# Encoder layer with three mixing branches, memory attention and feed-forward network

A Trainium2 kernel in Tile, and a series of changes to it. Each change is traced through the code, then its result is given.

The kernel writes its work as Python lists of steps. Each step takes prepared weight tiles, runs matmuls into PSUM tiles from `PB()` or `PT()`, and evacuates them on the scalar or vector engine. Beside the steps stand streams of small stages, such as row norms, transposes and operand forming, which `breathe`, `fill` and `until` issue between matmuls by an estimated clock per engine. Large operands live in 40 slots of tag "s" and small ones in 11 slots of tag "u", and a slot passes on when every access of its tile is finished. Most large products split their operands into a high and a low part and sum three matmuls, with intermediate results passing through DRAM scratch tensors. Data dependences recorded on the tiles supply the semaphores.

## The inputs

The reference program's inputs, by name, type and shape:

~~~text
x_prompt: float32 [1, 1024, 1024]
x_sample: float32 [1, 64, 1024]
cache_sb_k: float32 [1, 1, 256, 8, 128]
cache_sb_v: float32 [1, 1, 256, 8, 128]
cache_mem_k: float32 [1, 1, 256, 4, 256]
cache_mem_v: float32 [1, 1, 256, 4, 256]
mem_prompt: float32 [1, 256, 1024]
g_pre_mix: float32 [1, 1024]
w_in: float32 [1, 1024, 9216]
b_gate: float32 [1, 3072]
ln_sg_g: float32 [1, 1024]
ln_sg_b: float32 [1, 1024]
w_spatial: float32 [1, 4, 128, 128]
b_spatial: float32 [1, 4, 128]
g_mem: float32 [1, 1024]
w_mem_kv: float32 [1, 1024, 2048]
w_branch: float32 [1, 3, 1024, 1024]
w_out: float32 [1, 1024, 1024]
g_post_mix: float32 [1, 1024]
g_pre_ffn: float32 [1, 1024]
w_ffn_in: float32 [1, 1024, 5632]
w_ffn_out: float32 [1, 2816, 1024]
g_post_ffn: float32 [1, 1024]
~~~

## The kernel

This version passes the check below. Parts that the changes do not touch are left out, as marked.

~~~python
import math
from contextlib import ExitStack
import concourse.bass as bass
import concourse.tile as tile
from concourse import mybir
from concourse.masks import make_identity
from concourse._compat import with_exitstack
F32 = mybir.dt.float32
F32R = mybir.dt.float32r
AF = mybir.ActivationFunctionType
ALU = mybir.AluOpType
AX = mybir.AxisListType
P = 128
T = 1088
HT = 544
D = 1024
D_FF = 2816
EPS = 1e-6
PAST = 256
VD_GAP = 6
VD_LAG = 4
NSLOT = 40
NSMALL = 11
SUBS = {"a": (0, 288), "b": (288, 256)}
JCOL = [0, 128, 288, 416, 256]
OUT_GROUPS = [("a", 0, 288, [0, 1, 4]), ("b", 0, 128, [2]), ("b", 128, 128, [3])]
FORM_FROM = [1, 6, 0]
SB_LAG = 3
DVE_BIAS = 0
G_BIAS = 1
PE_COL = 0.000417
LA_FIRST = 2
O_GAP = 1
O_FIRST = 43
OT = 24
SB_GAP = 3
CR_EARLY = 1
CR_NEXT = 3
LA_OUT = 6
AH_FROM = 11
LA_MEM = 2
LA_WIN = 2
LA_F1 = 2
FIRST = ("a", "b")
LA_FIN = 2
LA_END = 4
RA_END = 4
LA_LAST = 10
LAST_K = 6
FS_GATE = [2, 9]
LA_BR = 4
BACKLOG = 3
BACKLOG_ATT = 1000
BACKLOG_MEM = 6
BACKLOG_OUT = 10
BACKLOG_END = 4
X_AHEAD = 4
AHEAD = 4
COST = {"pe": (0.0, 0.0), "act": (0.1, 0.00084), "dve": (0.07, 0.00105), "pool": (0.2, 0.0022)}
class Engine:
    def __init__(self, clocks, name, engine):
        self.clocks, self.name, self.engine = clocks, name, engine
# ... lines 63 to 73 left out
class Clocks:
    LATENCY = 0.15
    def __init__(self):
        self.t = {e: 0.0 for e in ("pe", "act", "dve", "pool", "sync", "bus")}
        self.wrote, self.read = {}, {}
    def account(self, e, op, outs, ins):
# ... lines 80 to 111 left out
        for x in outs:
            self.wrote[x.tensor.name] = (end, e)
    def at(self, *tiles):
        return max([self.wrote.get(x.tensor.name, (0,))[0] for x in tiles], default=0) + self.LATENCY
    def done(self, x):
        k = x.tensor.name
        return max(self.wrote.get(k, (0,))[0], self.read.get(k, (0,))[0])
# ... lines 119 to 134 left out
):
# ... lines 136 to 139 left out
    keep = ctx.enter_context(tc.tile_pool(name="keep", bufs=1))
    sm = ctx.enter_context(tc.tile_pool(name="sm", bufs=4))
    arena = ctx.enter_context(tc.tile_pool(name="arena", bufs=1))
    ps = ctx.enter_context(tc.tile_pool(name="ps", bufs=2, space=bass.MemoryType.PSUM))
    dram = ctx.enter_context(tc.tile_pool(name="dram", bufs=1, space=bass.MemoryType.DRAM))
    cnt = [0]
    def nm(s):
        cnt[0] += 1
        return f"{s}_{cnt[0]}"
    def A(shape, dt=F32, s="a"):
        return arena.tile(shape, dt, tag="s", name=nm(s), bufs=NSLOT)
    def U(shape, dt=F32, s="u"):
        return arena.tile(shape, dt, tag="u", name=nm(s), bufs=NSMALL)
    banks = {"b": [], "t": []}
    def PB():
        t = ps.tile([P, 1024], F32, tag="b", name=nm("pb"), bufs=3)
        banks["b"] = banks["b"][-2:] + [t]
        return t
    def PT():
        t = ps.tile([P, 512], F32, tag="t", name=nm("pt"), bufs=2)
        banks["t"] = banks["t"][-1:] + [t]
        return t
    def psum_free(tag, n=1):
        h = banks[tag]
        return clocks.done(h[n - 1]) if len(h) == (3 if tag == "b" else 2) else 0
    def dtile(shape, s):
        return dram.tile(shape, F32, tag=s, name=s)
    def f32(ap):
        return ap.bitcast(F32)
    def f32r(ap):
        return ap.bitcast(F32R)
    def load(dst, src):
        nc.sync.dma_start(dst, src)
    def store(dst, src):
        nc.sync.dma_start(dst, src)
    def act(out, in_, f=AF.Copy, **kw):
        nc.scalar.activation(out, in_, f, **kw)
    def sub(out, a, b):
        nc.vector.tensor_tensor(out, a, b, op=ALU.subtract)
    def add(out, a, b):
        nc.vector.tensor_tensor(out, a, b, op=ALU.add)
    def mul(out, a, b):
        nc.vector.tensor_tensor(out, a, b, op=ALU.mult)
    def lighter(src, n, cost_dve):
        t = at(src)
        return max(clock["dve"], t) + cost_dve < max(clock["act"], t) + 0.1 + 0.00084 * n
    def split(src, hi, lo):
        n = math.prod(list(src.shape)[1:])
        if src.space == bass.MemoryType.SB and lighter(src, n, DVE_BIAS + 0.07 + 0.00057 * n):
            nc.vector.tensor_copy(hi, src)
        else:
            act(hi, src)
        sub(lo, src, f32(hi))
    def mm3(out, wh, wl, xh, xl, start, stop):
        nc.tensor.matmul(out, lhsT=wh, rhs=xh, start=start, stop=False)
        nc.tensor.matmul(out, lhsT=wh, rhs=xl, start=False, stop=False)
        nc.tensor.matmul(out, lhsT=wl, rhs=xh, start=False, stop=stop)
    def tp(out, in_):
        n = in_.shape[0]
        nc.tensor.transpose(out, in_, ident[:n, :n])
    ident = keep.tile([P, P], F32, tag="ident", name="ident")
    make_identity(tc.nc, ident)
    mhalf = keep.tile([P, 1], F32, tag="mhalf", name="mhalf")
    nc.vector.memset(mhalf, -0.5)
    cols = keep.tile([P, 80], F32, tag="cols", name="cols")
# ... lines 205 to 207 left out
    vlast = keep.tile([P, 8, 9], F32, tag="vlast", name="vlast")
    ones1 = keep.tile([P, 1], F32, tag="ones1", name="ones1")
# ... lines 210 to 230 left out
    BACK = [BACKLOG_MEM]
    def later(n, fn, src=()):
        due.append((max([clock[e] for e in ("pe", "act", "dve")]) + 2.5 * n if n else at(*src), fn))
    def tick(all_=False):
        t = max(clock[e] for e in ("pe", "act", "dve"))
        i = 0
        while i < len(due):
            if all_ or due[i][0] <= t:
                due.pop(i)[1]()
            else:
                i += 1
    def stream(*stages):
        st = list(stages)
        streams.append(st)
        return st
    def background(gen, gap, gate=lambda: True):
        last = [clock["pe"]]
        def do():
# ... lines 249 to 262 left out
    def ready(t):
# ... lines 264 to 278 left out
        return now[1] if now else best and best[1]
    def breathe():
        tick()
        while clock["dve"] < clock["pe"] + BACK[0] and clock["act"] < clock["pe"] + BACK[0]:
            st = ready(0)
            if st is None:
                break
            go(st)
    def fill(t):
        while clock["pe"] < t - 0.2:
            st = ready(t - 0.2)
            if st is None:
                break
            go(st)
    def until(cond):
        while not cond():
            st = ready(float("inf"))
            if st is None:
                assert due
                tick(True)
            else:
                go(st)
# ... lines 301 to 307 left out
    CAP = [1 << 20]
    RA = [3]
    LA = [2]
    def get_raw(i):
        return raw_t[i]
    def get_wop(i):
# ... lines 314 to 322 left out
    def raws_ahead():
        while nraw[0] < len(raws) and first_wop[nraw[0]] <= nwop[0] + RA[0]:
            raw_t[nraw[0]] = raws[nraw[0]]()
            nraw[0] += 1
    def ahead(n):
        for _ in range(n):
            raws_ahead()
            wop_t[nwop[0]] = wops[nwop[0]]()
            for r in [r for r in raw_t if last_wop[r] == nwop[0]]:
                del raw_t[r]
            nwop[0] += 1
    def get_wop0():
        for _ in range(2):
            raw_t[nraw[0]] = raws[nraw[0]]()
            nraw[0] += 1
    first_wop, last_wop = {}, {}
    def wop(fn, *rs):
        wops.append(fn)
        for r in rs:
            first_wop.setdefault(r, len(wops) - 1)
            last_wop[r] = len(wops) - 1
        return len(wops) - 1
    pos = [0]
    def run(n):
        for _ in range(n):
            ws, fn = steps[pos[0]]
            pos[0] += 1
            tiles = [get_wop(w) for w in ws]
            fn(tiles)
            for w in ws:
                wop_t.pop(w, None)
    def raw_load(srcs, nk):
        def f():
            r = A([P, nk, 256], F32, "raw")
            w = 256 // len(srcs)
            for i, s in enumerate(srcs):
                load(r[:, :, i * w:(i + 1) * w], s.rearrange("(k p) m -> p k m", p=P))
            return r
        raws.append(f)
        return len(raws) - 1
# ... lines 363 to 366 left out
    X = {}
# ... lines 368 to 370 left out
    PCOL = {"a": (224, 512), "b": (512, 768), "ab": (224, 768)}
    TCOL = {"a": (0, 288), "b": (288, 544), "ab": (0, 544)}
    def strassen_unit(halves, consume, phases=("ab",)):
# ... lines 374 to 376 left out
        def blk(i):
            r = get_raw(r0 if i in ("11", "21") else r1)
            return r[:, :, :P] if i[0] == "1" else r[:, :, P:]
        def mk(name):
            def f():
                if name[0] == "A":
                    return wsplit(blk(name[1:]))
                s = st
                if name == "S2":
                    s["S1"], s["S2"] = U([P, 4, P]), U([P, 4, P])
                    add(s["S1"], blk("21"), blk("22"))
                    sub(s["S2"], s["S1"], blk("11"))
                elif name == "S3":
                    s["S3"] = U([P, 4, P])
                    sub(s["S3"], blk("11"), blk("21"))
                elif name == "S4":
                    s["S4"] = U([P, 4, P])
                    sub(s["S4"], blk("12"), s["S2"])
                return wsplit(s[name])
            return wop(f, *{"A11": [r0], "A12": [r1], "S2": [r0, r1], "S3": [r0], "S1": [], "S4": [r1],
                            "A22": [r1]}[name])
        def products(subs):
            lo_, hi_ = TCOL[subs]
            pl, ph = PCOL[subs]
            v = {}
            def product(w, xname, post):
                def f(tiles):
                    wt = tiles[0] if tiles else st.pop("w" + w)
                    if not tiles:
                        if not st.get("n"):
                            st["n"] = []
                            raws_ahead()
                        ahead(len(st["n"]) in (2, 4, 5, 6))
                        st["n"].append(w)
                    if subs != phases[-1]:
                        st["w" + w] = wt
                    fill(psum_free("b"))
                    pt = PB()
                    for s in subs:
                        c0, c1 = PCOL[s]
                        until(lambda: READY.get((xname, s), 0) >= SUBS[s][1])
                        xh, xl = X[xname, s]
                        fill(at(wt, xh, xl))
                        for k in range(4):
                            mm3(pt[:, c0:c1], wt[:, 0, k, :], wt[:, 1, k, :], xh[:, k, :], xl[:, k, :], k == 0, k == 3)
                        if s != subs[-1]:
                            breathe()
                    post(pt[:, pl:ph])
                    breathe()
                steps.append(([mk(w)] if subs == phases[0] else [], f))
            def C(m, t):
                return st["c"][m][:, t * HT + lo_:t * HT + hi_]
            def u():
                return U([P, HT])[:, lo_:hi_]
# ... lines 431 to 447 left out
            def p3(pt):
                add(C(0, 1), pt, v["U4"])
# ... lines 450 to 463 left out
    CHUNKS = [(0, "a"), (0, "b"), (1, "a"), (1, "b")]
# ... lines 465 to 467 left out
    def conv_pair(parts, xf, halves, evac, post=None, pre=None, kept=None, first=True, last=True):
        rs = [raw_load(srcs, nk) for srcs, nk in parts] if first else []
        def mk(i, m):
            nk = parts[i][1]
            def f():
                return wsplit(get_raw(rs[i])[:, :, m * P:(m + 1) * P], nk)
            return wop(f, rs[i])
        for m in range(2):
            ws = [mk(i, m) for i in range(len(parts))] if first else []
            K = sum(nk for _, nk in parts)
            def f(tiles, m=m, K=K):
                if not first:
                    tiles = kept[m]
                    ahead(AH_OUT[0] < 0)
                    AH_OUT[0] -= 1
                if kept is not None:
                    kept[m] = None if last else tiles
                if pre:
                    pre(m)
                for hi, chunks in enumerate(halves):
                    fill(psum_free("b"))
                    pt = PB()
                    for (t, s, out) in chunks:
                        k = 0
                        for i, (_, nk) in enumerate(parts):
                            for kk in range(nk):
                                xh, xl = xf(k, t, s)
                                if kk == 0:
                                    fill(at(tiles[i], xh, xl))
                                mm3(out(pt), tiles[i][:, 0, kk, :], tiles[i][:, 1, kk, :], xh, xl,
                                    k == 0, k == K - 1)
                                k += 1
                            if i < len(parts) - 1 or (t, s) != chunks[-1][:2]:
                                breathe()
                    evac(m, hi, pt)
                    breathe()
                    if post:
                        post(m, hi)
            steps.append((ws, f))
    def cols_of(a, b):
        return lambda pt: pt[:, a:b]
    HALVES = [[(t, s, cols_of(*PCOL[s])) for s in "ab"] for t in range(2)]
# ... lines 510 to 523 left out
    def nrows(i):
        return P if i < 8 else 64
# ... lines 526 to 530 left out
    def rstd_of(ss, n):
        r = sm.tile([P, 1], F32, tag="rstd", name=nm("rstd"), bufs=12)[:ss.shape[0]]
        nc.vector.tensor_scalar(r, ss, 1.0 / n, EPS, op0=ALU.mult, op1=ALU.add)
        nc.gpsimd.tensor_tensor(r, r, mhalf[:ss.shape[0]], op=ALU.pow)
        return r
    def rms_stage(x, d, junk=None):
        def sq():
            xx = d["x"] = x()
            n = xx.shape[0]
            d["j"] = junk()[:n] if junk else xx
            ss = sm.tile([P, 1], F32, tag="ss1", name=nm("ss1"))[:n]
            act(d["j"] if junk else A([P, D], F32, "junk")[:n], xx, AF.Square, accum_out=ss)
            d["r"] = rstd_of(ss, D)
        return ("act", lambda: at(x()), sq)
    def scale_stage(get):
        def need():
            d = get()
            return None if d is None else at(d["r"])
        def sc():
            d = get()
            x, o = d["x"], d.pop("j")
            if lighter(x, D, 0.07 + 0.00057 * D):
                nc.vector.tensor_scalar(o, x, d["r"], None, op0=ALU.mult)
            else:
                act(o, x, scale=d["r"])
            d["x"] = o
            d["scaled"] = True
        return ("act", need, sc)
    def tr4(d):
        src = d["x"]
        n = src.shape[0]
        for h in range(2):
            pt = PT().rearrange("p (k q) -> p k q", k=4)
            for k in range(4):
                tp(pt[:, k, :n], src[:, (4 * h + k) * P:(4 * h + k + 1) * P])
            yield slice(4 * h, 4 * h + 4), pt[:, :, :n]
        d.clear()
    def gain(out, src, g):
        n = src.shape[2]
        t = at(src)
        if max(clock["dve"], t) + 0.07 + 0.0042 * n < max(clock["act"], t) + 4 * (0.1 + 0.00084 * n) + G_BIAS:
            mul(out, src, g.unsqueeze(2).to_broadcast([P, 4, n]))
        else:
            for k in range(4):
                act(out[:, k], src[:, k], scale=g[:, k:k + 1])
    def padd(out, a, b):
        nc.gpsimd.tensor_tensor(out, a, b, op=ALU.add)
    def psub(out, a, b):
        nc.gpsimd.tensor_tensor(out, a, b, op=ALU.subtract)
    READY = {}
    def form_stages(j, get, gcol, gate=lambda: True):
        s = "a" if j in (0, 1, 4) else "b"
        c = JCOL[j] - SUBS[s][0]
        n = P if j < 4 else 32
        d = {}
        def put(name, src):
            if (name, s) not in READY:
                x_alloc(name, s)
            hi, lo = X[name, s]
            split(src, hi[:, :, c:c + n], lo[:, :, c:c + n])
            READY[name, s] = READY.get((name, s), 0) + n
        def tile_ready(i):
            def need():
                x = get(i)
                return None if x is None or "scaled" not in x or not gate() else max(at(x["x"]), psum_free("t"))
            return need
# ... lines 597 to 613 left out
        def v():
            b0, b1 = d["b0"], d["b1"]
            return b0[:, :4], b0[:, 4:], b1[:, :4], b1[:, 4:]
        def f3():
            b11, b21, b12, b22 = v()
            sub(b11, b12, b11)
            t2 = d["t2"] = U([P, 4, n], F32, "t2")
            sub(t2, b22, b11)
            put("T2", t2)
        def f4():
            b11, b21, b12, b22 = v()
            psub(b12, b22, b12)
            sub(b21, b21, d.pop("t2"))
            put("T1", b11)
        def f5():
            b11, b21, b12, b22 = v()
            put("T3", b12)
        def f6():
            b11, b21, b12, b22 = v()
            put("B22", b22)
        def f7():
            put("T4", v()[1])
        def from_b(rank, fn):
            return ("dve", lambda: at(d["b1"]), fn, rank)
        i0 = 2 * j if j < 4 else 8
        return [scale_stage(lambda: get(i0)), ("pe", tile_ready(i0), f0), ("dve", lambda: at(d["b0"]), f1)] + \
            ([scale_stage(lambda: get(2 * j + 1)), ("pe", tile_ready(2 * j + 1), f2)] if j < 4 else []) + \
            [from_b(k + 1, fn) for k, fn in enumerate((f3, f4, f5, f6, f7))]
    MH = {}
    def memkv_pair(h, kv):
        col = kv * D + h * 256
        parts = [([w_mem_kv[0, kh * 512:(kh + 1) * 512, col:col + 256]], 4) for kh in range(2)]
        st = {}
        def evac(m, hi, pt):
            if m == 0:
                st["t"] = U([P, 2, 256], F32, "mkT")
            act(st["t"][:, m, :], pt[:, :256])
            if m == 1:
                stream(("pe", lambda: max(at(st["t"]), psum_free("t")), fin))
        def fin():
            t = st["t"]
            pt = PT().rearrange("p (m d) -> p m d", m=2)
            for m in range(2):
                for dt in range(2):
                    tp(pt[:, m, dt * P:(dt + 1) * P], t[:, dt, m * P:(m + 1) * P])
            o = U([P, 2, 256], F32, "mko")
            nc.vector.tensor_copy(o, pt)
            dst = mem_v_prompt if kv else mem_k_prompt
            hl = A([P, 2, 2, 256], F32R, "mhl")
            split(o if kv else t, hl[:, 0], hl[:, 1])
            def put():
                store(dst[0, 0, :, h, :].rearrange("(m p) d -> p m d", p=P), o)
                store((memv if kv else memk)[h], f32(hl).rearrange("p s m d -> p (s m d)"))
            later(0, put, (o, hl))
        conv_pair(parts, lambda k, t, s: (MH["h"][k // 4][:, k % 4, :], MH["l"][k // 4][:, k % 4, :]),
                  [[(0, "a", cols_of(0, 256))]], evac)
    for h in range(4):
        for kv in range(2):
            memkv_pair(h, kv)
    n_mem = len(steps)
    def win_halves(col):
        return [[w_in[0, kh * 512:(kh + 1) * 512, col:col + 256]] for kh in range(2)]
    def rows_out(dst, f=None):
        def g(p):
            def consume(c):
                for m in range(2):
                    if f is not None:
                        act(c[m], c[m], f)
                for m in range(2):
                    later(0, lambda m=m: store(dst[2 * p + m], c[m]), [c[m]])
            return consume
        return g
    def split_out(dst, c):
        hi = A([P, T], F32R, "rowh")
        act(hi, c)
        sub(c, c, f32(hi))
        later(0, lambda: store(dst[0], f32(hi)), [hi])
        later(0, lambda: store(dst[1], c), [c])
    def q_out(dst):
        def g(p):
            def consume(c):
# ... lines 695 to 698 left out
    def gates_out(p):
# ... lines 700 to 705 left out
        return consume
    def transposed(c, fin):
        o = A([P, 9, P], F32, "tm")
        def grp(q):
            def g():
                pt = PT()
# ... lines 712 to 725 left out
    def k_out(p):
        def consume(c):
            for m in range(2):
                h = 2 * p + m
                def fin(o, h=h, m=m):
                    tm_store(sb_k_prompt, sb_k_sample, h, o)
                    split_out(kT[h], c[m])
                transposed(c[m], fin)
        return consume
    def v_out(p):
        def consume(c):
            for m in range(2):
                h = 2 * p + m
                act(vlast[:, h, :8], c[m][:, :1024].rearrange("p (j q) -> p j q", j=8)[:, :, P - 1])
                act(vlast[:, h, 8:], c[m][:, T - 1:])
                def fin(o, h=h):
                    tm_store(sb_v_prompt, sb_v_sample, h, o)
                    store(vtS[h][1:].rearrange("(j p) d -> p j d", p=P), o[:, :8, :])
                    store(vsS[h, 257:], o[64:, 8, :])
# ... lines 745 to 757 left out
    VD = {"at": 0, "n": 0, "stored": 0}
    def v_diff(h):
# ... lines 760 to 771 left out
        def sp():
# ... lines 773 to 776 left out
            later(0, lambda: store(vS[h][0], f32(hi).rearrange("p j d -> p (j d)")), [hi])
            def put():
                store(v8S[h], b[64:, 8, :])
                store(vS[h][1], a[:, :8, :].rearrange("p j d -> p (j d)"))
                VD["stored"] += 1
# ... lines 782 to 785 left out
    def vg_out(p):
        def consume(c):
            for m in range(2):
                ct = 2 * p + m
                act(c[m], c[m], AF.Gelu_apprx_tanh)
                def fin(o, ct=ct):
                    store(vgS[:8, :, ct * P:(ct + 1) * P].rearrange("t p d -> p t d"), o[:, :8, :])
                    store(vgS[8, :64, ct * P:(ct + 1) * P], o[64:, 8, :])
                transposed(c[m], fin)
        return consume
    COL = {n: i * D for i, n in enumerate(["q", "k", "v", "u", "sv", "mq", "g"])}
# ... lines 797 to 801 left out
    BR = [2, 1, 0]
    M = {}
    def load_o(b, t, s, gate=lambda: True):
        o0, n = SUBS[s]
        a = t * HT + o0
        for kh in range(2):
            d = {}
            def ld(kh=kh, d=d):
                r = d["r"] = A([P, 4, n], F32, "oraw")
                load(r, osc[b][kh * 4:kh * 4 + 4, :, a:a + n].rearrange("k p n -> p k n"))
            def sp(kh=kh, d=d):
                name = f"B{kh + 1}{t + 1}"
                x_alloc(name, s)
                split(d.pop("r"), *X[name, s])
                READY["o", b, t, s, kh] = True
            def ld2(kh=kh):
                pair = []
                for i in range(2):
# ... lines 820 to 828 left out
    O_READY = {}
    XR = {}
# ... lines 831 to 840 left out
    def branch_pair(bi, b, p):
        parts = [([w_branch[0, b, kh * 512:(kh + 1) * 512, p * 256:p * 256 + 256]], 4) for kh in range(2)]
        def pre(m):
            g = M["g"] = A([P, T], F32, "grow")
            load(g, gsc[b * 8 + 2 * p + m])
        def evac(m, t, pt):
            c = 2 * p + m
            src = pt[:, 224:768]
            if t == 0 and bi == 0:
                M["acc"][c] = A([P, T], F32, "acc")
            dst = M["acc"][c][:, t * HT:(t + 1) * HT]
            g = M["g"][:, t * HT:(t + 1) * HT]
            if bi == 0:
                mul(dst, src, g)
            else:
                mul(g, src, g)
                add(dst, dst, g)
# ... lines 858 to 873 left out
    n_branch = len(steps) - n_mem - n_win
    def post_stages(i, cols_y, rst, res_load, d, gate):
        n = nrows(i)
        def ld():
# ... lines 878 to 888 left out
        return [("sync", lambda: 0 if gate() else None, ld),
                ("pe", lambda: max(at(d["x"], rst(), *d["y"][1]), psum_free("t")) if rst() is not None else None, tr)]
    def tiles_of(js):
        return [8 for j in js if j == 4] + [2 * j + t for t in range(2) for j in js if j < 4]
    def tile_cols(Y, i, c, pad_n=2):
# ... lines 894 to 900 left out
        return lambda m: pad[:, m, :], [pad]
    def row_stats(tiles, sq, c, R):
        v = {}
        def cols_():
# ... lines 905 to 914 left out
    def row_rms(tiles, v):
        r = sm.tile([P, 5], F32, tag="rst5", name=nm("rst5"))
        t = PT()
        for n, i in enumerate(tiles):
            nc.tensor.matmul(t[:nrows(i), n:n + 1], lhsT=v[i], rhs=ones1, start=True, stop=True)
        k = sum(i == 8 for i in tiles)
        for rows, a, b in ((64, 0, k), (P, k, len(tiles))):
            if b > a:
                nc.vector.tensor_scalar(r[:rows, a:b], t[:rows, a:b], 1.0 / D, EPS, op0=ALU.mult, op1=ALU.add)
                nc.gpsimd.tensor_tensor(r[:rows, a:b], r[:rows, a:b], mhalf[:rows].to_broadcast([rows, b - a]),
                                        op=ALU.pow)
        return {i: r[:nrows(i), n:n + 1] for n, i in enumerate(tiles)}
    def mix_tail(js, Y, sq, c, grp):
        H, R = {}, {}
        tiles = tiles_of(js)
        row_stats(tiles, sq, c, R)
        done = [0]
        for n, i in enumerate(tiles):
            d = {}
            st = post_stages(i, lambda i=i: tile_cols(Y, i, c), lambda i=i: R.get(i),
                             lambda i=i: load_tile(i, x_prompt[0], x_sample[0], "xres"), d,
                             lambda n=n: n < done[0] + AHEAD)
            def keep_x2(i=i, d=d):
                def put(o=d["o"]):
                    r = 0
                    for t0, n in tile_rows(i):
                        store(x2sc[t0:t0 + n], o[r:r + n])
                        r += n
                later(0, put, [d["o"]])
            h = {}
            e1, n1, a = rms_stage(lambda d=d: d["o"], h, lambda d=d: d["x"])
            def sq_(a=a, k=keep_x2, d=d, h=h, i=i):
                k()
                a()
                d.clear()
                H[i] = h
                done[0] += 1
            stream(*st, (e1, n1, sq_))
        for j in js:
            stream(*form_stages(j, lambda i, pop=False: H.pop(i) if pop else H.get(i), c_gffn,
                                lambda: pos[0] >= n_out_last + FORM_FROM[grp]))
    AH_OUT = [AH_FROM]
    WOUT = [{} for _ in range(4)]
    def out_pair(s, c, n, js, p):
        grp = [g[3] for g in OUT_GROUPS].index(js)
        kw = {"kept": WOUT[p], "first": grp == 0, "last": grp == len(OUT_GROUPS) - 1}
        def post(m, hi):
            if p == 3 and m == 1 and s not in [g[0] for g in OUT_GROUPS[grp + 1:]]:
                for k2 in range(4):
                    del XR[s, k2]
        kw["post"] = post
        parts = [([w_out[0, kh * 512:(kh + 1) * 512, p * 256:p * 256 + 256]], 4) for kh in range(2)]
        AU = U if n == 128 else A
        def evac(m_, hi, pt):
            m = 2 * p + m_
            if m == 0:
                M["Y"] = []
                M["sq"] = A([P, 2, n], F32, "ysum")
            if m % 2 == 0:
                M["Y"].append(AU([P, 2, 2, n], F32, "yT"))
            src = pt.rearrange("p (t c) -> p t c", t=2)[:, :, :n] if n > 128 else \
                pt[:, :2 * n].rearrange("p (t c) -> p t c", t=2)
            act(M["Y"][m // 2][:, m % 2], src, scale=c_gpm[:, m:m + 1])
            if m == 0:
                act(M["sq"], src, AF.Square)
            else:
                q = A([P, 2, n], F32, "ysq")
                act(q, src, AF.Square)
                (add if m == 7 else padd)(M["sq"], M["sq"], q)
            if m == 7:
                mix_tail(js, M["Y"], M["sq"], SUBS[s][0] + c, grp)
        if n > 128:
            def xf(k, t, s_):
                hi, lo = XR[s, k // 2]
                return hi[:, k % 2, t, c:c + n], lo[:, k % 2, t, c:c + n]
            conv_pair(parts, xf, [[(t, s, cols_of(512 * t, 512 * t + n)) for t in range(2)]], evac, **kw)
        else:
            def xf(k, t, s_):
                hi, lo = XR[s, k // 2]
                return hi[:, k % 2, :, c:c + n], lo[:, k % 2, :, c:c + n]
            conv_pair(parts, xf, [[(0, s, lambda pt: pt[:, :2 * n].rearrange("p (t c) -> p t c", t=2))]], evac, **kw)
# ... lines 996 to 1001 left out
    STORED, ROW = set(), {}
    def forms(f, x):
        k = f % 11
        def put(names):
            for n, src in names:
                store(fS[n][k], src)
                STORED.add((n, k))
# ... lines 1009 to 1041 left out
    NK = 11
    FO = {}
# ... lines 1044 to 1063 left out
        def f():
            if (h, k) not in FO:
                FO[h, k] = A([P, 2, 512], F32, "fw")
            load(FO[h, k][:, m], w_ffn_out[0, (h * NK + k) * P:(h * NK + k + 1) * P, m * 512:(m + 1) * 512])
            return FO[h, k][:, m]
# ... lines 1069 to 1071 left out
        def f():
            until(lambda: (name, k) in STORED)
            x = U([P, 512], F32, "fa")
            load(x, fS[name][k])
            return x
# ... lines 1077 to 1084 left out
    FORM = {"p1": "A11", "p2": "A12", "p3": "S4", "p5": "S1", "p6": "S2", "p7": "S3", "p4": "A22"}
    FSTEPS = [(name, k) for name in FORM for k in range(NK)]
    NEW = {"p1": (0, 0), "p2": (1, 0), "p3": (1, 1)}
    PLACE = {"p1": (0, 0), "p2": (1, 0), "p3": (1, 1), "p5": (0, 1), "p6": (1, 1), "p7": (0, 0), "p4": (1, 0)}
# ... lines 1089 to 1098 left out
    SUMS = {}
# ... lines 1100 to 1115 left out
    SAMPLE = {"p1": (0, True, True), "p2": (1, True, True), "p3": (1, True, False), "p5": (0, False, True)}
# ... lines 1117 to 1152 left out
    SQ, RES = {}, {}
    def square(j, m, src):
        n = src.shape[0]
        ss = sm.tile([P, 1], F32, tag="ssf", name=nm("ssf"), bufs=18)[:n]
        act(U([P, 512], F32, "junk")[:n], src, AF.Square, accum_out=ss)
        SQ.setdefault(j, {})[m] = (ss, src)
        if len(SQ[j]) == 2:
# ... lines 1160 to 1163 left out
            def ld():
                x = RES[j] = A([P, D], F32, "x2r")[:n_]
                load(x, x2sc[j * P:j * P + n_])
            def put(m):
                src = SQ[j][m][1]
                x = RES[j][:, m * 512:(m + 1) * 512]
                nc.vector.scalar_tensor_tensor(x, src, SQ[j]["r"], x, op0=ALU.mult, op1=ALU.add)
# ... lines 1171 to 1184 left out
    def pair(pt):
        return pt.rearrange("p (i n) -> p i n", i=2)
# ... lines 1187 to 1221 left out
    def fout_step(name, k):
        ws = fout_ops(name, k)
        def f(tiles):
            w, a = tiles
            if name == "p6" and k == 0:
                FO["g"] = A([P, D], F32, "gpf")
                load(FO["g"], g_post_ffn.to_broadcast([P, D]))
            for jp in range(2):
                if k == 0:
                    fill(psum_free("b"))
                    FO["pt", jp] = PB()
                pt = FO["pt", jp]
                fill(at(w, a))
                fout_mm(pt, a, w, jp, (2 * jp, 2 * jp + 1), k)
                if k == NK - 1:
                    fout_post(name, jp, pt)
                breathe()
            if name in SAMPLE:
                until(lambda: ("s", SAMPLE[name][0]) in FO)
                fout_sample(name, w, k)
        steps.append((ws, f))
    def fout_last():
        kept = []
        def first(k, ws):
            def f(tiles):
                w, a = tiles
                if k == 0:
                    LA[0] = LA_LAST
                if k >= LAST_K:
                    kept.append((w, a))
                    return
                for jp in range(2):
                    if k == 0:
                        fill(psum_free("b"))
                        FO["pt", jp] = PB()
                    fill(at(w, a))
                    fout_mm(FO["pt", jp], a, w, jp, (2 * jp, 2 * jp + 1), k)
                    breathe()
            steps.append((ws, f))
        def rest(j):
            def f(tiles):
                pt = FO["pt", j // 2]
                for k, (w, a) in enumerate(kept):
                    fout_mm(pt, a, w, j // 2, (j,), LAST_K + k)
                last_tile(j, pt)
                breathe()
# ... lines 1268 to 1279 left out
    CR = {}
    def cross_load(h):
        s = CR[h] = {}
        s["k"], s["v"] = A([P, 2, 2, 256], F32, "kv"), A([P, 2, 2, 256], F32, "kv")
        cc = s["cc"] = A([P, 2, 2, 256], F32, "cc")
        s["q"] = [(A([P, T], F32, "mqh"), A([P, T], F32, "mql")) for _ in range(2)]
        load(cc[:, 0], cache_mem_k[0, 0, :, h, :].rearrange("(m p) d -> p m d", p=P))
        load(s["k"].rearrange("p s m d -> p (s m d)"), memk[h])
        for dt in range(2):
            for i in range(2):
                load(s["q"][dt][i], mqT[2 * h + dt][i])
        load(s["v"].rearrange("p s m d -> p (s m d)"), memv[h])
        load(cc[:, 1], cache_mem_v[0, 0, :, h, :].rearrange("(m p) d -> p m d", p=P))
        s["q"] = [(f32r(a), f32r(b)) for a, b in s["q"]]
        s["k"], s["v"] = f32r(s["k"]), f32r(s["v"])
    def cross_prep(h):
        s = CR[h]
        t = PT().rearrange("p (d m) -> p d m", d=2)
        for dt in range(2):
            for m in range(2):
                tp(t[:, dt, m * P:(m + 1) * P], s["cc"][:, 0, m, dt * P:(dt + 1) * P])
        s["c"] = A([P, 2, 2, 256], F32R, "chl")
        split(t, s["c"][:, 0], s["c"][:, 1])
        s["left"] = 3
    def cross_all():
        scale = 256 ** -0.5
        es, pts, sums = {}, {}, {}
        def sc(h, g):
            s = CR[h]
            nt = 4 if g < 2 else 1
            kk = s["k"] if g < 2 else s["c"]
            z = (PB() if g < 2 else PT())[:, :nt * 256].rearrange("p (t m) -> p t m", t=nt)
            for ti in range(nt):
                a = (g * 4 + ti) * P if g < 2 else T - P
                for dt in range(2):
                    qh, ql = s["q"][dt]
                    mm3(z[:, ti, :], qh[:, a:a + P], ql[:, a:a + P], kk[:, 0, dt, :], kk[:, 1, dt, :], dt == 0, dt == 1)
            mx = sm.tile([P, 4], F32, tag="mx", name=nm("mx"))
            sume = sm.tile([P, 4], F32, tag="sume", name=nm("sume"))
            e = A([P, 4, 256], F32, "e")
            nc.vector.tensor_reduce(mx[:, :nt], z, axis=AX.X, op=ALU.max)
            nc.vector.tensor_scalar(mx[:, :nt], mx[:, :nt], -scale, None, op0=ALU.mult)
            for ti in range(nt):
                act(e[:, ti, :], z[:, ti, :], AF.Exp, bias=mx[:, ti:ti + 1], scale=scale,
                    accum_out=sume[:, ti:ti + 1])
            es[h, g], sums[h, g] = e, sume
# ... lines 1326 to 1348 left out
        def pv(h, g):
# ... lines 1350 to 1372 left out
            last = s["left"] == 0
            def put():
                for i, x in enumerate((f32(hi), lo)):
                    store(osm[i][2 * h:2 * h + 2, :, c0:c0 + n].rearrange("r p n -> p r n"), x)
                if last and h == 3:
                    O_READY[2] = 0
# ... lines 1379 to 1402 left out
    SG = {}
# ... lines 1404 to 1431 left out
    def sg_norm():
        done = [0]
        for i in range(9):
# ... lines 1435 to 1439 left out
            def stats(i=i, n=n, d=d):
                v = d["v"]
                st = sm.tile([P, 2, 6], F32, tag="bnst", name=nm("bnst"))
                mv = d["mv"] = sm.tile([P, 2], F32, tag="bnmv", name=nm("bnmv"))[:n]
# ... lines 1444 to 1447 left out
            def norm(i=i, d=d):
                v, mv = d["v"], d["mv"]
                nc.vector.tensor_scalar(v, v, mv[:, 0:1], d["r"], op0=ALU.subtract, op1=ALU.mult)
            def put(i=i, n=n, d=d):
                store(vgS[i][:n], d["v"])
                done[0] += 1
                if i < 8:
                    d.clear()
# ... lines 1456 to 1471 left out
    def sg_spatial():
        done = [0]
        for ct in range(8):
            g = ct // 2
            sl = slice(ct * P, (ct + 1) * P)
            d = {}
            def ld(ct=ct, sl=sl, d=d):
                v, u = d["v"], d["u"] = A([P, 9, P], F32, "vct"), A([P, T], F32, "urow")
                load(v[:, :8, :], vgS[:8, :, sl].rearrange("t p d -> p t d"))
                load(v[:64, 8, :], vgS[8, :64, sl])
                load(u, uT[ct])
            def mix(ct=ct, g=g, d=d):
# ... lines 1484 to 1494 left out
                nc.vector.scalar_tensor_tensor(o[:, 1024:], zs[:, :64], gc, SG["bias"][:, ct, :64],
                                               op0=ALU.mult, op1=ALU.add)
            def gate(d=d):
                mul(d["v"], d["v"], d["u"])
            def put(ct=ct, d=d):
                store(osc[1][ct], d["v"])
                d.clear()
                done[0] += 1
                if ct == 7:
                    SG.clear()
                    O_READY[1] = 0
# ... lines 1506 to 1508 left out
    SB = {}
# ... lines 1510 to 1539 left out
    BATCH = [[(0, 0), (2, 128), (1, 512)], [(3, 0), (8, 512)], [(4, 0)], [(5, 0)], [(6, 0)], [(7, 0)]]
    def length(i):
        return 320 if i == 8 else (i + 1) * P
# ... lines 1543 to 1557 left out
    def sb_all():
# ... lines 1559 to 1561 left out
        def z(h, b):
# ... lines 1563 to 1566 left out
            L = sum(length(i) for i, _ in BATCH[b])
# ... lines 1568 to 1582 left out
        def scan(h, b):
            pr = As[h, b]
            L = sum(length(i) for i, _ in BATCH[b])
# ... lines 1586 to 1622 left out
        def av(h, g):
# ... lines 1624 to 1643 left out
            if g == 3:
                o = osb.pop(h)
                del SB[h]
                def put():
                    store(osc[0][h], o)
                    if h == 7:
                        O_READY[0] = 0
                later(0, put, [o])
        AFTER = {0: [0], 1: [1, 8], 3: [2], 5: [3]}
# ... lines 1653 to 1655 left out
        N = len(items)
# ... lines 1657 to 1684 left out
    for j in range(2):
        xt = A([P, D], F32, "mt")
        load(xt, mem_prompt[0, j * P:(j + 1) * P, :])
        mt.append(xt)
    vecs = U([80, P], F32, "vecs")
    r = 0
    for v, n in ((g_mem, 8), (g_pre_mix, 8), (g_pre_ffn, 8), (ln_sg_g, 8), (ln_sg_b, 8), (b_gate, 24),
                 (g_post_mix, 8), (g_post_ffn, 8)):
        load(vecs[r:r + n, :], v.rearrange("o (r p) -> (o r) p", p=P))
        r += n
    get_wop0()
    MH["h"] = [A([P, 4, 256], F32R, "memh") for _ in range(2)]
    MH["l"] = [A([P, 4, 256], F32R, "meml") for _ in range(2)]
    for j in range(2):
        d = {}
        def fm(j=j, d=d):
            bt = A([P, 8, P], F32, "bt")
            for k, p in tr4(d):
                gain(bt[:, k], p, c_gmem[:, k])
            for q in range(2):
                split(bt[:, 4 * q:4 * q + 4], MH["h"][q][:, :, j * P:(j + 1) * P],
                      MH["l"][q][:, :, j * P:(j + 1) * P])
            READY["mem"] = READY.get("mem", 0) + 1
        stream(rms_stage(lambda j=j: mt[j], d), scale_stage(lambda d=d: d if "r" in d else None),
               ("pe", lambda d=d: max(at(d["x"]), psum_free("t")) if "cols" in READY else None, fm))
    until(lambda: not any(st[0][0] == "act" for st in streams))
    pt = PT()
    tp(pt[:, :80], vecs)
    nc.vector.tensor_copy(cols, pt[:, :80])
    READY["cols"] = True
    until(lambda: READY.get("mem") == 2)
    mt.clear()
    H, N = {}, {}
    for n, i in enumerate([0, 1, 2, 3, 8, 4, 5, 6, 7]):
        def ld(i=i):
            H[i] = load_tile(i, x_prompt[0], x_sample[0])
        d = {}
        e1, n1, a = rms_stage(lambda i=i: H[i], d)
        def sq_(a=a, i=i, d=d):
            a()
            del H[i]
            N[i] = d
# ... lines 1727 to 1746 left out
    background(cache_diffs(), 2)
    run(7 * 4)
    background(sg_setup(), 2)
    run(7 * 4)
    sg_spatial()
    for h in range(8):
        v_diff(h)
    run(n_win - 7 * 25 - CR_EARLY)
    p0 = pos[0]
    stream(("sync", lambda: 0 if pos[0] > p0 else None, lambda: cross_load(0)),
           ("sync", lambda: 0 if pos[0] > p0 + CR_NEXT else None, lambda: cross_load(1)),
           ("pe", lambda: max(at(CR[0]["cc"]), psum_free("t")), lambda: cross_prep(0)))
    run(7 + CR_EARLY - 2)
    until(lambda: 0 in CR)
    cross = cross_all()
    for _ in range(2):
        next(cross)
        run(1)
    BACK[0] = BACKLOG_ATT
    def other():
        sb_load(0)
        for _ in range(4):
            yield
        sb_prep(0)
        yield
        yield from sb_all()
    ot = other()
    until(lambda: 1 in CR and "c" in CR[0])
    for n, _ in enumerate(cross):
        tick()
        if n >= OT - 2:
            next(ot)
    while "z_done" not in SB:
        next(ot)
        breathe()
    background(ot, SB_GAP)
    BACK[0] = BACKLOG
    LA[0] = LA_BR
    run(n_branch)
    M["acc"].clear()
    READY.clear()
    LA[0] = LA_OUT
    BACK[0] = BACKLOG_OUT
# ... lines 1790 to 1807 left out
_INS = ['x_prompt', 'x_sample', 'cache_sb_k', 'cache_sb_v', 'cache_mem_k', 'cache_mem_v', 'mem_prompt',
        'g_pre_mix', 'w_in', 'b_gate', 'ln_sg_g', 'ln_sg_b', 'w_spatial', 'b_spatial', 'g_mem', 'w_mem_kv',
        'w_branch', 'w_out', 'g_post_mix', 'g_pre_ffn', 'w_ffn_in', 'w_ffn_out', 'g_post_ffn']
_OUTS = [((1, 1024, 1024), 'float32'), ((1, 64, 1024), 'float32'),
# ... lines 1812 to 1815 left out
def kernel(**inputs):
# ... lines 1817 to 1823 left out
    for name in _INS:
        a = _np.ascontiguousarray(inputs[name])
        arrays[f"in_{name}_dram"] = a
        args.append(nc.dram_tensor(f"in_{name}_dram", a.shape, _mybir.dt.from_np(a.dtype), kind="ExternalInput").ap())
    for i, (shape, dtype) in enumerate(_OUTS):
        dt = _mybir.dt.from_np(_np.dtype(dtype))
        args.append(nc.dram_tensor(f"out_{i}_dram", shape, dt, kind="ExternalOutput").ap())
# ... lines 1831 to 1835 left out
~~~

## The check

Each version is built for the chip and then run in the instruction-level simulator with its race detector on. The run must end, and the outputs must be finite and agree with the reference within bounds. A version can fail by a data race (a PSUM bank conflict among them), a semaphore race, a deadlock, NaN or inf, wrong values, a read of memory that it has not written, or a refusal by the build. The simulator fills memory that was never written with NaN and refuses most reads of bytes that still belong to an earlier tile. Tile gives a tile its slot at its first write; tiles of one tag take their slots in the order in which the code first writes them, while other ready work may be reordered; a deadlock over slots is found when the kernel is built.

## Change 1, to the kernel above

This one passes the check and is taken as given; some later changes start from it.

~~~diff
--- before.py
+++ after.py
@@ -34,7 +34,7 @@
 O_FIRST = 43
 OT = 24
 SB_GAP = 3
-CR_EARLY = 1
+CR_EARLY = 2
 CR_NEXT = 3
 LA_OUT = 6
 AH_FROM = 11
@@ -1756,10 +1756,10 @@
     stream(("sync", lambda: 0 if pos[0] > p0 else None, lambda: cross_load(0)),
            ("sync", lambda: 0 if pos[0] > p0 + CR_NEXT else None, lambda: cross_load(1)),
            ("pe", lambda: max(at(CR[0]["cc"]), psum_free("t")), lambda: cross_prep(0)))
-    run(7 + CR_EARLY - 2)
+    run(7 + CR_EARLY - 4)
     until(lambda: 0 in CR)
     cross = cross_all()
-    for _ in range(2):
+    for _ in range(4):
         next(cross)
         run(1)
     BACK[0] = BACKLOG_ATT
@@ -1774,7 +1774,7 @@
     until(lambda: 1 in CR and "c" in CR[0])
     for n, _ in enumerate(cross):
         tick()
-        if n >= OT - 2:
+        if n >= OT - 4:
             next(ot)
     while "z_done" not in SB:
         next(ot)
~~~

## Change 2, on top of change 1

This one passes the check and is taken as given; a later change starts from it.

~~~diff
--- before.py
+++ after.py
@@ -24,7 +24,8 @@
 SUBS = {"a": (0, 288), "b": (288, 256)}
 JCOL = [0, 128, 288, 416, 256]
 OUT_GROUPS = [("a", 0, 288, [0, 1, 4]), ("b", 0, 128, [2]), ("b", 128, 128, [3])]
-FORM_FROM = [1, 6, 0]
+FORM_FROM = [-6, 6, 0]
+FORM_REST = 1
 SB_LAG = 3
 DVE_BIAS = 0
 G_BIAS = 1
@@ -403,10 +404,10 @@
                 def f(tiles):
                     wt = tiles[0] if tiles else st.pop("w" + w)
                     if not tiles:
-                        if not st.get("n"):
-                            st["n"] = []
+                        st.setdefault("n", [])
+                        if len(st["n"]) == 2:
                             raws_ahead()
-                        ahead(len(st["n"]) in (2, 4, 5, 6))
+                        ahead(len(st["n"]) in (4, 5, 6))
                         st["n"].append(w)
                     if subs != phases[-1]:
                         st["w" + w] = wt
@@ -573,12 +574,8 @@
         else:
             for k in range(4):
                 act(out[:, k], src[:, k], scale=g[:, k:k + 1])
-    def padd(out, a, b):
-        nc.gpsimd.tensor_tensor(out, a, b, op=ALU.add)
-    def psub(out, a, b):
-        nc.gpsimd.tensor_tensor(out, a, b, op=ALU.subtract)
     READY = {}
-    def form_stages(j, get, gcol, gate=lambda: True):
+    def form_stages(j, get, gcol, gate=lambda: True, gate2=lambda rank: True):
         s = "a" if j in (0, 1, 4) else "b"
         c = JCOL[j] - SUBS[s][0]
         n = P if j < 4 else 32
@@ -622,7 +619,7 @@
             put("T2", t2)
         def f4():
             b11, b21, b12, b22 = v()
-            psub(b12, b22, b12)
+            sub(b12, b22, b12)
             sub(b21, b21, d.pop("t2"))
             put("T1", b11)
         def f5():
@@ -634,7 +631,7 @@
         def f7():
             put("T4", v()[1])
         def from_b(rank, fn):
-            return ("dve", lambda: at(d["b1"]), fn, rank)
+            return ("dve", lambda: at(d["b1"]) if gate2(rank) else None, fn, rank)
         i0 = 2 * j if j < 4 else 8
         return [scale_stage(lambda: get(i0)), ("pe", tile_ready(i0), f0), ("dve", lambda: at(d["b0"]), f1)] + \
             ([scale_stage(lambda: get(2 * j + 1)), ("pe", tile_ready(2 * j + 1), f2)] if j < 4 else []) + \
@@ -924,6 +921,7 @@
                 nc.gpsimd.tensor_tensor(r[:rows, a:b], r[:rows, a:b], mhalf[:rows].to_broadcast([rows, b - a]),
                                         op=ALU.pow)
         return {i: r[:nrows(i), n:n + 1] for n, i in enumerate(tiles)}
+    SQUARED = [0] * len(OUT_GROUPS)
     def mix_tail(js, Y, sq, c, grp):
         H, R = {}, {}
         tiles = tiles_of(js)
@@ -944,6 +942,7 @@
             h = {}
             e1, n1, a = rms_stage(lambda d=d: d["o"], h, lambda d=d: d["x"])
             def sq_(a=a, k=keep_x2, d=d, h=h, i=i):
+                SQUARED[grp] += 1
                 k()
                 a()
                 d.clear()
@@ -952,7 +951,9 @@
             stream(*st, (e1, n1, sq_))
         for j in js:
             stream(*form_stages(j, lambda i, pop=False: H.pop(i) if pop else H.get(i), c_gffn,
-                                lambda: pos[0] >= n_out_last + FORM_FROM[grp]))
+                                lambda: pos[0] >= n_out_last + FORM_FROM[grp],
+                                lambda rank: (rank < 2 or pos[0] >= n_out_last + FORM_REST) and
+                                (grp != len(OUT_GROUPS) - 2 or SQUARED[-1] == len(tiles_of(OUT_GROUPS[-1][3])))))
     AH_OUT = [AH_FROM]
     WOUT = [{} for _ in range(4)]
     def out_pair(s, c, n, js, p):
@@ -980,7 +981,7 @@
             else:
                 q = A([P, 2, n], F32, "ysq")
                 act(q, src, AF.Square)
-                (add if m == 7 else padd)(M["sq"], M["sq"], q)
+                add(M["sq"], M["sq"], q)
             if m == 7:
                 mix_tail(js, M["Y"], M["sq"], SUBS[s][0] + c, grp)
         if n > 128:
~~~

## Change 3, on top of change 1

~~~diff
--- before.py
+++ after.py
@@ -542,14 +542,20 @@
             act(d["j"] if junk else A([P, D], F32, "junk")[:n], xx, AF.Square, accum_out=ss)
             d["r"] = rstd_of(ss, D)
         return ("act", lambda: at(x()), sq)
+    DIAG = [0]
     def scale_stage(get):
         def need():
             d = get()
-            return None if d is None else at(d["r"])
+            return None if d is None or d["j"] is d["x"] and DIAG[0] == 3 else at(d["r"])
         def sc():
             d = get()
             x, o = d["x"], d.pop("j")
-            if lighter(x, D, 0.07 + 0.00057 * D):
+            if o is x:
+                DIAG[0] += 1
+                n = x.shape[0]
+                g = d["g"] = sm.tile([P, P], F32, tag="diag", name=nm("diag"), bufs=3)[:n, :n]
+                nc.vector.tensor_scalar(g, ident[:n, :n], d["r"], None, op0=ALU.mult)
+            elif lighter(x, D, 0.07 + 0.00057 * D):
                 nc.vector.tensor_scalar(o, x, d["r"], None, op0=ALU.mult)
             else:
                 act(o, x, scale=d["r"])
@@ -557,12 +563,18 @@
             d["scaled"] = True
         return ("act", need, sc)
     def tr4(d):
-        src = d["x"]
+        src, g = d["x"], d.get("g")
         n = src.shape[0]
         for h in range(2):
             pt = PT().rearrange("p (k q) -> p k q", k=4)
             for k in range(4):
-                tp(pt[:, k, :n], src[:, (4 * h + k) * P:(4 * h + k + 1) * P])
+                a = src[:, (4 * h + k) * P:(4 * h + k + 1) * P]
+                if g is None:
+                    tp(pt[:, k, :n], a)
+                else:
+                    nc.tensor.matmul(pt[:, k, :n], lhsT=a, rhs=g, start=True, stop=True)
+            if g is not None and h == 1:
+                DIAG[0] -= 1
             yield slice(4 * h, 4 * h + 4), pt[:, :, :n]
         d.clear()
     def gain(out, src, g):
@@ -640,8 +652,8 @@
             ([scale_stage(lambda: get(2 * j + 1)), ("pe", tile_ready(2 * j + 1), f2)] if j < 4 else []) + \
             [from_b(k + 1, fn) for k, fn in enumerate((f3, f4, f5, f6, f7))]
     MH = {}
-    def memkv_pair(h, kv):
-        col = kv * D + h * 256
+    def memk_pair(h):
+        col = h * 256
         parts = [([w_mem_kv[0, kh * 512:(kh + 1) * 512, col:col + 256]], 4) for kh in range(2)]
         st = {}
         def evac(m, hi, pt):
@@ -658,18 +670,55 @@
                     tp(pt[:, m, dt * P:(dt + 1) * P], t[:, dt, m * P:(m + 1) * P])
             o = U([P, 2, 256], F32, "mko")
             nc.vector.tensor_copy(o, pt)
-            dst = mem_v_prompt if kv else mem_k_prompt
             hl = A([P, 2, 2, 256], F32R, "mhl")
-            split(o if kv else t, hl[:, 0], hl[:, 1])
+            split(t, hl[:, 0], hl[:, 1])
             def put():
-                store(dst[0, 0, :, h, :].rearrange("(m p) d -> p m d", p=P), o)
-                store((memv if kv else memk)[h], f32(hl).rearrange("p s m d -> p (s m d)"))
+                store(mem_k_prompt[0, 0, :, h, :].rearrange("(m p) d -> p m d", p=P), o)
+                store(memk[h], f32(hl).rearrange("p s m d -> p (s m d)"))
             later(0, put, (o, hl))
         conv_pair(parts, lambda k, t, s: (MH["h"][k // 4][:, k % 4, :], MH["l"][k // 4][:, k % 4, :]),
                   [[(0, "a", cols_of(0, 256))]], evac)
+    def memv_pair(h):
+        col = D + h * 256
+        st = {}
+        def mk(r, q):
+            return wop(lambda: wsplit2(get_raw(r)[:, 2 * q:2 * q + 2, :]), r)
+        def wsplit2(src):
+            t = A([P, 2, 2, 256], F32R, "whl")
+            split(src, t[:, 0], t[:, 1])
+            return t
+        def fin():
+            o = st["o"]
+            hl = A([P, 2, 2, 256], F32R, "mhl")
+            split(o, hl[:, 0], hl[:, 1])
+            def put():
+                store(mem_v_prompt[0, 0, :, h, :].rearrange("(m p) d -> p m d", p=P), o)
+                store(memv[h], f32(hl).rearrange("p s m d -> p (s m d)"))
+            later(0, put, (o, hl))
+        for kh in range(2):
+            r = raw_load([w_mem_kv[0, kh * 512:(kh + 1) * 512, col:col + 256]], 4)
+            ws = [mk(r, q) for q in range(2)]
+            def f(tiles, kh=kh):
+                if kh == 0:
+                    fill(psum_free("b"))
+                    st["p"] = PB()
+                for q, w in enumerate(tiles):
+                    fill(at(w, MH["h"][kh], MH["l"][kh]))
+                    for m in range(2):
+                        for k in range(2):
+                            sl = (slice(None), 2 * q + k, slice(m * P, m * P + P))
+                            mm3(st["p"][:, m * 512:m * 512 + 256], MH["h"][kh][sl], MH["l"][kh][sl],
+                                w[:, 0, k], w[:, 1, k], kh == q == k == 0, kh == q == k == 1)
+                    breathe()
+                if kh == 1:
+                    st["o"] = U([P, 2, 256], F32, "mko")
+                    act(st["o"], st.pop("p").rearrange("p (m n) -> p m n", m=2)[:, :, :256])
+                    stream(("dve", lambda: at(st["o"]), fin))
+                    breathe()
+            steps.append((ws, f))
     for h in range(4):
-        for kv in range(2):
-            memkv_pair(h, kv)
+        memk_pair(h)
+        memv_pair(h)
     n_mem = len(steps)
     def win_halves(col):
         return [[w_in[0, kh * 512:(kh + 1) * 512, col:col + 256]] for kh in range(2)]
~~~

The change folds the row scale into the transpose as a matmul with a diagonal tile, counted by DIAG, and computes memory values row-major in memv_pair. Two things are to be checked: whether a stream holding one of the three diag tiles can always reach its tr4, and whether the two accumulations in st["p"] stay intact across both steps of memv_pair.

`rms_stage` makes `d["j"]` the same object as `d["x"]` when it gets no `junk`; only such streams take a diag tile. The two memory streams raise `DIAG[0]` to 2, under the 3 that `need` refuses. Their "cols" comes from `tp(pt[:, :80], vecs)`, which uses `ident`, and `until(lambda: READY.get("mem") == 2)` brings the count back to 0. In `form_stages` each scale stage is followed in its own stream by that tile's "pe" stage, and `tile_ready` never tests `DIAG`. Its `gate` is true by default, and the streams of `mix_tail`, which pass one, have a `junk` and hold no diag tile. `tr4` subtracts after all eight matmuls on `g` are issued, so a fourth first write waits only on issued readers. No holder needs a further diag tile.

`PB()` gives 1024 float32 columns, two banks. Block `m` uses columns from `m * 512`, and `kh == q == k == 0` starts each block once. By the Trainium skill's PSUM page a start clears written bits only in its own 2 KiB bank. Each step adds 12 matmuls per block, and index `2 * q + k` matches the slice in `mk`. Only the second step's `act` reads the tile, so it keeps its slot and both sums are complete.

Verdict: it passes the check.

Result: the version passed the check.

## Change 4, on top of change 2

~~~diff
--- before.py
+++ after.py
@@ -639,8 +639,27 @@
     MH = {}
     def memkv_pair(h, kv):
         col = kv * D + h * 256
-        parts = [([w_mem_kv[0, kh * 512:(kh + 1) * 512, col:col + 256]], 4) for kh in range(2)]
+        rs = [raw_load([w_mem_kv[0, kh * 512:(kh + 1) * 512, col:col + 256]], 4) for kh in range(2)]
         st = {}
+        def step(m):
+            def f(tiles):
+                w = tiles or st["w"]
+                st["w"] = w
+                fill(psum_free("b"))
+                pt = PB()
+                for kh in range(2):
+                    fill(at(w[kh], MH["x"][kh]))
+                    for k in range(4):
+                        products(pt, w[kh], MH["x"][kh], m, k, kh == k == 0, kh == 1 and k == 3)
+                    breathe()
+                evac(m, 0, pt)
+                breathe()
+                if m == 1:
+                    del st["w"]
+            steps.append(([wop(lambda r=r: get_raw(r), r) for r in rs] if m == 0 else [], f))
+        def products(pt, w, x, m, k, start, stop):
+            a, b = (x, w) if kv else (w, x)
+            nc.tensor.matmul(pt[:, :256], lhsT=a[:, k, m * P:(m + 1) * P], rhs=b[:, k, :], start=start, stop=stop)
         def evac(m, hi, pt):
             if m == 0:
                 st["t"] = U([P, 2, 256], F32, "mkT")
@@ -662,8 +681,8 @@
                 store(dst[0, 0, :, h, :].rearrange("(m p) d -> p m d", p=P), o)
                 store((memv if kv else memk)[h], f32(hl).rearrange("p s m d -> p (s m d)"))
             later(0, put, (o, hl))
-        conv_pair(parts, lambda k, t, s: (MH["h"][k // 4][:, k % 4, :], MH["l"][k // 4][:, k % 4, :]),
-                  [[(0, "a", cols_of(0, 256))]], evac)
+        for m in range(2):
+            step(m)
     for h in range(4):
         for kv in range(2):
             memkv_pair(h, kv)
@@ -1694,17 +1713,12 @@
         load(vecs[r:r + n, :], v.rearrange("o (r p) -> (o r) p", p=P))
         r += n
     get_wop0()
-    MH["h"] = [A([P, 4, 256], F32R, "memh") for _ in range(2)]
-    MH["l"] = [A([P, 4, 256], F32R, "meml") for _ in range(2)]
+    MH["x"] = [A([P, 4, 256], F32, "memx") for _ in range(2)]
     for j in range(2):
         d = {}
         def fm(j=j, d=d):
-            bt = A([P, 8, P], F32, "bt")
             for k, p in tr4(d):
-                gain(bt[:, k], p, c_gmem[:, k])
-            for q in range(2):
-                split(bt[:, 4 * q:4 * q + 4], MH["h"][q][:, :, j * P:(j + 1) * P],
-                      MH["l"][q][:, :, j * P:(j + 1) * P])
+                gain(MH["x"][k.start // 4][:, :, j * P:(j + 1) * P], p, c_gmem[:, k])
             READY["mem"] = READY.get("mem", 0) + 1
         stream(rms_stage(lambda j=j: mt[j], d), scale_stage(lambda d=d: d if "r" in d else None),
                ("pe", lambda d=d: max(at(d["x"]), psum_free("t")) if "cols" in READY else None, fm))
~~~

The change computes the memory keys and values with single float32 matmuls on the raw weights and MH["x"], exchanging the operands for values. Two things are to be checked: whether each raw tile keeps its slot until the second step has read it through st["w"], and whether st["t"] has the layout that fin transposes and stores for both values of kv.

`step(0)` carries two wops that return the raw tiles themselves, and `st["w"] = w` keeps the list. `step(1)` has an empty list, takes `st["w"]`, and deletes it after its matmuls. Dropping the entry in `raw_t` removes a dictionary reference only; a slot is released after all accesses of its tile, the second step's included. The raw tiles stay intact.

A matmul gives `lhsT.T @ rhs`. For keys `a` is `w`, so `st["t"][:, m, :]` holds 128 features of block `m` against 256 positions. For values `a` is `x`, so it holds 128 positions of block `m` against 256 features.

`fin` has no branch on the layout: `tp(pt[:, m, dt * P:(dt + 1) * P], t[:, dt, m * P:(m + 1) * P])` transposes in both cases. That turns keys into position rows. For values, `o` at position r and feature c receives the value of position c and feature r. `store(dst[0, 0, :, h, :]` writes this to `mem_v_prompt`, and `split(o if kv else t, ...)` puts the same matrix into `memv`, which `cross_load` reads. Every head's 256 by 256 value matrix is transposed, finite but wrong.

Verdict: it gives wrong values.

Result: the version gave wrong values.

~~~text
output 0 (1, 1024, 1024): relative error 1.188e-01 (under 2e-2 is asked for); farthest at (0, 412, 199): 1.7646315097808838 for 0.5051199793815613
output 1 (1, 64, 1024): relative error 1.074e-06 (under 2e-2 is asked for); farthest at (0, 1, 284): 3.7262444496154785 for 3.726252555847168
output 2 (1, 1, 1024, 8, 128): relative error 5.874e-07 (under 2e-2 is asked for); farthest at (0, 0, 902, 5, 67): 3.685654640197754 for 3.685659408569336
output 3 (1, 1, 1024, 8, 128): relative error 5.874e-07 (under 2e-2 is asked for); farthest at (0, 0, 207, 5, 48): -2.358227491378784 for -2.3582231998443604
output 4 (1, 1, 256, 4, 256): relative error 4.833e-07 (under 2e-2 is asked for); farthest at (0, 0, 138, 2, 174): -3.744227409362793 for -3.7442219257354736
[cut]
~~~

## Change 5, on top of change 3

~~~diff
--- before.py
+++ after.py
@@ -1755,8 +1755,8 @@
                       MH["l"][q][:, :, j * P:(j + 1) * P])
             READY["mem"] = READY.get("mem", 0) + 1
         stream(rms_stage(lambda j=j: mt[j], d), scale_stage(lambda d=d: d if "r" in d else None),
-               ("pe", lambda d=d: max(at(d["x"]), psum_free("t")) if "cols" in READY else None, fm))
-    until(lambda: not any(st[0][0] == "act" for st in streams))
+               ("pe", lambda d=d: max(at(d["x"], d["g"]), psum_free("t")) if "cols" in READY else None, fm))
+    until(lambda: len([st for st in streams if len(st) == 1]) == 2)
     pt = PT()
     tp(pt[:, :80], vecs)
     nc.vector.tensor_copy(cols, pt[:, :80])
~~~

The change makes the memory transposes' ready time include d["g"], and makes the wait before the vecs transpose count streams with one stage left. Two things are to be checked: whether exactly two streams have one stage left at some evaluation of that condition, so that until ends, and whether d["g"] exists whenever the stage's ready function evaluates it.

Each memory stream lists three stages: `rms_stage`, `scale_stage` and the "pe" stage. The third returns `None` while "cols" is missing from `READY`, and `READY["cols"] = True` stands after the wait. The second needs "r" in `d` and `DIAG[0]` other than 3; the two streams find 0 and 1 there. Both therefore come to one remaining stage and cannot leave it. No other printed call of `stream` runs before the wait: the rest stand in steps, in functions called later, or further down, so no third stream is counted. `until` tests its condition before each `go(st)`, so the arrival of the second stream is seen as a count of two. What follows, `tp(pt[:, :80], vecs)` and the copy into `cols`, reads nothing of these streams, and `until(lambda: READY.get("mem") == 2)` collects both afterwards.

The new expression is conditional: `"cols" in READY` is evaluated first, so `d["g"]` is not looked up before the wait ends. The memory call of `rms_stage` passes no `junk`, hence `o is x` in `sc`, which sets `d["g"]` one stage earlier in the same stream. `d.clear()` runs inside `tr4`, called by `fm`, the stage being guarded. The key is present at every lookup.

Verdict: it passes the check.

Result: the version passed the check.
